# A change to a kernel

A Trainium2 kernel in Tile for eight cores. Each change is traced through the code before it is run; then its result is given, and at the end why.

## The inputs

From the reference program:

~~~python
D_MODEL = 1024
BATCH = 1
SEQ = 1024
DEPTH = 1
CHUNK = 64
D_MIX = D_MODEL
NORM_EPS = 1e-5
GLA_HEADS = 4
GLA_WIDTH = 3 * D_MIX // 8
GLA_DV = GLA_WIDTH // GLA_HEADS
GLA_DK = GLA_DV // 2
GLA_GATE_RANK = 16
GLA_GATE_TEMP = 16.0
RET_HEADS = 4
RET_WIDTH = 3 * D_MIX // 8
RET_DV = RET_WIDTH // RET_HEADS
RET_DK = RET_DV // 2
ROPE_BASE = 10000.0
S5_WIDTH = D_MIX - GLA_WIDTH - RET_WIDTH
S5_GROUP_DIM = 16
S5_GROUPS = S5_WIDTH // S5_GROUP_DIM
S5_STATE = 64
N_EXPERTS = 32
TOP_K = 4
D_FF = D_MODEL
SWIGLU_LIMIT = 7.0
SWIGLU_ALPHA = 1.702
EXPERT_BLOCK = 128
IN_SIZES = (GLA_HEADS * GLA_DK, GLA_HEADS * GLA_DK, GLA_WIDTH, GLA_WIDTH, GLA_GATE_RANK,
            RET_HEADS * RET_DK, RET_HEADS * RET_DK, RET_WIDTH, RET_WIDTH, S5_WIDTH)
IN_COLS = sum(IN_SIZES)
kernel_name = 'hybrid_gla_retnet_s5_moe_adaln'
_first_inputs = setup_float32
_narrow_inputs = setup_float32
~~~

The reference program's inputs, by name, type and shape, before any split over the cores:

~~~text
x: bfloat16 [1, 1024, 1024]
c: bfloat16 [1, 1024]
norm1_w: bfloat16 [1, 1024]
norm2_w: bfloat16 [1, 1024]
w_mod: bfloat16 [1, 1024, 6144]
b_mod: bfloat16 [1, 6144]
w_in: bfloat16 [1, 1024, 2576]
gla_w_a2: bfloat16 [1, 16, 192]
gla_b_a: bfloat16 [1, 192]
gla_norm_w: bfloat16 [1, 384]
ret_norm_w: bfloat16 [1, 384]
s5_a_re: bfloat16 [1, 16, 64]
s5_a_im: bfloat16 [1, 16, 64]
s5_log_dt: bfloat16 [1, 16]
s5_b_re: bfloat16 [1, 16, 64, 16]
s5_b_im: bfloat16 [1, 16, 64, 16]
s5_c_re: bfloat16 [1, 16, 16, 64]
s5_c_im: bfloat16 [1, 16, 16, 64]
s5_d: bfloat16 [1, 256]
s5_w_glu: bfloat16 [1, 256, 256]
s5_b_glu: bfloat16 [1, 256]
w_out: bfloat16 [1, 1024, 1024]
router_w: bfloat16 [1, 1024, 32]
router_b: bfloat16 [1, 32]
w_up: bfloat16 [1, 32, 1024, 2048]
b_up: bfloat16 [1, 32, 2048]
w_down: bfloat16 [1, 32, 1024, 1024]
b_down: bfloat16 [1, 32, 1024]
final_norm_w: bfloat16 [1024]
~~~

## The kernel

This version passes the check below. Parts that the changes do not touch are left out, as marked.

~~~python
import math
import numpy as np
# ... lines 3 to 8 stand in the diff
U32 = mybir.dt.uint32
ALU = mybir.AluOpType
ACTF = mybir.ActivationFunctionType
AX = mybir.AxisListType
GROUPS = [list(range(8))]
DBG = None
CAP = 256
NB = CAP // 128
EPS = 1e-5
ALPHA = 1.702
# ... lines 19 to 30 left out
def _const_tables():
# ... lines 32 to 35 left out
    for r in range(8):
# ... lines 37 to 40 left out
        for h in range(8):
            if h < 4:
                sc = np.exp(lg[h] * (t - 63))
            else:
                sc = np.exp(-lg[h - 4] * (t - 63)) * 48 ** -0.5
            rc[:, h, 0], rc[:, h, 1] = c * sc[:, None], c * sc[:, None]
            rs[:, h, 0], rs[:, h, 1] = -s * sc[:, None], s * sc[:, None]
# ... lines 48 to 60 left out
    def put(name, arr):
        arr = np.broadcast_to(np.asarray(arr, np.float64), (128, np.asarray(arr).shape[1]))
        cols[name] = (sum(p.shape[1] for p in parts), arr.shape[1])
        parts.append(arr)
    put("ident", np.eye(128))
    put("tp1", np.arange(1, 129)[None, :].astype(float))
    put("tri", ((k <= m).astype(float) - (k <= 63)) / 16.0)
    put("ends", np.concatenate([(k <= 63) / 16.0, (k > 63) / 16.0], 1))
    put("ustrict", (k < m).astype(float))
    put("causal", (k <= m).astype(float))
# ... lines 71 to 75 left out
    put("iota", 1 + np.arange(CAP)[None, :].astype(float))
    put("p", k.astype(float))
    put("glmask", (k // 16 % 2 == np.arange(2)[None, :]).astype(float))
    return core.astype(np.float32), np.concatenate(parts, 1).astype(np.float32), cols
def kernel(tc, ins, outs):
# ... lines 81 to 85 left out
    V, S, G, T = nc.vector, nc.scalar, nc.gpsimd, nc.tensor
    pid = nc.partition_id()
# ... lines 88 to 90 left out
    import contextlib
    es = contextlib.ExitStack()
    with es:
        big = es.enter_context(tc.sbuf_pool(name="big", bufs=1))
        cp = es.enter_context(tc.sbuf_pool(name="cst", bufs=1))
        ps = es.enter_context(tc.psum_pool(name="ps", bufs=8))
        dram = es.enter_context(tc.tile_pool(name="dram", bufs=1, space=bass.MemoryType.DRAM))
        UP = [0, 32768, 65536]
        DN = [131072, 147456, 98304, 114688]
        state = {"n": 0}
        def psum(shape, dt=F32):
            state["n"] += 1
# ... lines 103 to 108 stand in the diff
        man.enter_context(tc.manual_schedule())
        class _Mix:
            def tile(self, shape, dt, name):
                return mxp.tile(shape, dt, name=name)
        mx = _Mix()
        WM = 106752
        regions = {
            "ang": UP[1], "rot2": UP[1] + 8192, "COS": UP[1] + 16384, "SIN": UP[1] + 20480,
            "TC": UP[1] + 24576, "TS": UP[1] + 28672, "eB": DN[1], "zc": DN[1], "zs": DN[1] + 4096,
            "Bw": DN[1] + 8192,
        }
        NA, NVB = 30, 100
# ... lines 121 to 123 left out
        def vload(eng, dst, o, items):
            for nm, src, n in items:
                eng.dma_start(out=dst[o:o + n, :], in_=src[tuple(slice(None) for _ in src.shape)].flatten().rearrange("(a b) -> a b", b=128))
                vo[nm] = o
                o += n
        heavy = []
        def heavy_dma(out_ap, in_ap, after=None):
            i = nc.sync.dma_start(out=out_ap, in_=in_ap)
            sync = mybir.DependencyInfo(mybir.DependencyClass.Sync, mybir.DependencyReason.DATA)
            if len(heavy) >= 2:
                tc.add_manual_dep(i.ins, heavy[-2].ins.name, sync, reason="two weight pieces in flight")
            if after is not None:
                tc.add_manual_dep(i.ins, after.ins.name, sync, reason="the exchange goes first")
            heavy.append(i)
        mod = cp.tile([128, 8, 6], F32, name="mod")
        mod_cc = tc.collective(replica_groups=GROUPS, shared_outs=[mod[:]], sems=1)
        cc = mod_cc.__enter__()
        cst = cp.tile([128, cst_np.shape[1]], F32, name="cst")
        w_in_t = bt("w_in_t", [128, 8, 2576], BF, 65536)
        w_mod_t = bt("w_mod_t", [128, 8, 768], BF, WM)
        w_mod_d = ins["w_mod"][0].rearrange("(k p) c -> p k c", p=128)
# ... lines 145 to 147 left out
        x_t = cp.tile([128, 1024], BF, name="x_t")
# ... lines 149 to 153 left out
        nc.sync.dma_start(out=aimb[:], in_=ins["s5_a_im"][0])
        nc.sync.dma_start(out=w_mod_t[:, 4:8, :], in_=w_mod_d[:, 4:8, :])
        vload(nc.sync, vrA, 8, [("bmod", ins["b_mod"], 6), ("n1", ins["norm1_w"], 8), ("n2", ins["norm2_w"], 8)])
        nc.sync.dma_start(out=x_t[:], in_=ins["x"][0])
        nc.sync.dma_start(out=cst[:, 256:], in_=cst_dram[:, 256:])
        def C(name):
            o, n = CC[name]
            return cst[:, o:o + n]
        core_t = bt("core_t", [128, 800], F32, 125504)
        nc.gpsimd.dma_start(out=core_t[:], in_=core_dram[bass.ds(pid, 1), :, :].rearrange("o p f -> (o p) f"))
        bx = mx.tile([128, 16, 16], BF, name="bx")
        by = mx.tile([128, 16, 16], BF, name="by")
        bre = ins["s5_b_re"][0].rearrange("g p h -> p g h")
        bim = ins["s5_b_im"][0].rearrange("g p h -> p g h")
# ... lines 168 to 173 left out
        cre = ins["s5_c_re"][0].rearrange("(b g) h p -> (g h) b p", b=2)
        cim = ins["s5_c_im"][0].rearrange("(b g) h p -> (g h) b p", b=2)
        rwb = cp.tile([128, 8, 32], BF, name="rwb")
        rbb = cp.tile([128, 32], BF, name="rbb")
        w_in_d = ins["w_in"][0].rearrange("(k p) c -> p k c", p=128)
        for lo, hi in [(2320, 2576), (1152, 1552), (0, 384), (384, 768), (1552, 1936), (768, 1152), (1936, 2320)]:
            heavy_dma(w_in_t[:, :, lo:hi], w_in_d[:, :, lo:hi])
        wup, wdn = {}, {}
        def load_up(e, off, after=None):
            wup[e] = bt(f"wup{e}", [128, 8, 2048], BF, off)
            src = ins["w_up"][0, e].rearrange("(k p) c -> p k c", p=128)
            for q in range(4):
                heavy_dma(wup[e][:, 2 * q:2 * q + 2, :], src[:, 2 * q:2 * q + 2, :], after)
                after = None
        def load_dn(e, off, after=None):
            wdn[e] = bt(f"wdn{e}", [128, 8, 1024], BF, off)
            src = ins["w_down"][0, e].rearrange("(k p) c -> p k c", p=128)
            for q in range(2):
                heavy_dma(wdn[e][:, 4 * q:4 * q + 4, :], src[:, 4 * q:4 * q + 4, :], after)
                after = None
# ... lines 194 to 199 stand in the diff
            tmp = cp.tile([128, width], F32, name=f"rt{state['n']}", tag=f"rstd{width}")
            state["n"] += 1
            S.activation(tmp[:], ss, ACTF.Ln, bias=epst[:], scale=1.0 / n)
            S.activation(dst, tmp[:], ACTF.Exp, scale=-0.5)
        hpi = cp.tile([128, 1], F32, name="hpi")
        V.memset(hpi[:], math.pi / 2)
        S.preload_act_table_set("natural_log_exp_and_others")
        dt = mx.tile([16, 1], F32, name="dt")
        S.activation(dt[:], ldt[:], ACTF.Exp)
        S.preload_act_table_set("silu_and_others")
        vc_ps = psum([128, 8], BF)
        T.transpose(vc_ps[:], vrA[0:8, :], identb[0:8, 0:8])
# ... lines 212 to 214 left out
        S.activation(cond[:], vtc[:], ACTF.Silu)
# ... lines 216 to 224 left out
        par_ps = psum([128, 4, 16])
# ... lines 226 to 231 left out
        tp1 = C("tp1")
        tA = bt("tA", full, F32, regions["ang"])
        tI = bt("tI", full, I32, regions["rot2"])
        COS = bt("COS", full, BF, regions["COS"])
        SIN = bt("SIN", full, BF, regions["SIN"])
        eB = bt("eB", full, BF, regions["eB"])
# ... lines 238 to 283 left out
        inc = cc.remote_dma_broadcast_einops(mod[:], mod_mine[:], remote_sem=cc.sems[0], repeat="R p f -> S p R f")
        cc.wait_inc(cc.sems[0], inc, acquire=[mod[:]])
        mod_cc.__exit__(None, None, None)
        modf = mod[:].rearrange("p r f -> p (r f)")
        sh1, sc1, g1c, sh2, sc2, g2c = [modf[:, 8 * i:8 * i + 8] for i in range(6)]
# ... lines 289 to 354 left out
        for v, (i1, i2) in enumerate([(3, 6), (4, 7)]):
# ... lines 356 to 378 left out
        part = dram.tile([1024 + CAP, 1024], BF, name="part")
        zt2 = bt("zt2", [128, 1024], BF, 129024)
# ... lines 381 to 383 left out
        A2 = cp.tile([128, 8], F32, name="A2")
# ... lines 385 to 388 left out
        at = mx.tile([8, 128], F32, name="at")
        gd = dram.tile([48, 128], F32, name="gd")
        ad = dram.tile([8, 128], F32, name="ad")
# ... lines 392 to 397 left out
        rot2 = bt("rot2", full, F32, regions["rot2"])
# ... lines 399 to 435 left out
        pay_cc = tc.collective(replica_groups=GROUPS, shared_outs=[pall[:]], sems=1)
        cc = pay_cc.__enter__()
# ... lines 438 to 490 left out
        for hh in range(2):
            p = psum([128, 4, 128])
# ... lines 493 to 495 left out
            sc_ps.append(p)
        xe_ps = psum([128, 16])
        T.matmul(xe_ps[:], identf, ze2[:, 0], start=True, stop=False)
        T.matmul(xe_ps[:], C("jmat"), ze2[:, 1], start=False, stop=True)
        V.tensor_copy(pay[:, 194:210], xe_ps[:])
        cneg = bt("cneg", [128, 2, 2, 2, 64], BF, DN[1] + 6144)
# ... lines 502 to 507 left out
        G.tensor_tensor(sm2[:, :, 0:8], sexp[:, :, 0:8], msk.unsqueeze(1).to_broadcast(bsh), ALU.mult)
# ... lines 509 to 512 left out
        inc = cc.remote_dma_broadcast_einops(pall[:], pay[:], remote_sem=cc.sems[0], repeat="R p f -> S p R f")
        cc.wait_inc(cc.sems[0], inc, acquire=[pall[:]])
        pay_cc.__exit__(None, None, None)
        vload(nc.sync, vrB, 0, [("d", ins["s5_d"], 2), ("bglu", ins["s5_b_glu"], 2), ("bup", ins["b_up"], 64), ("bdn", ins["b_down"], 32)])
        order = [2, 0, 1, 3]
        load_up(order[0], UP[0])
        nc.sync.dma_start(out=gd[:], in_=gt[:])
        nc.sync.dma_start(out=ad[:], in_=at[:])
        nc.sync.dma_start(out=g1b[:], in_=gd[16:24, :].rearrange("a b -> (a b)").partition_broadcast(128))
        w_out_t = bt("w_out_t", [128, 8, 1024], BF, DN[0])
        w_out_d = ins["w_out"][0].rearrange("(k p) c -> p k c", p=128)
        for q in range(2):
            heavy_dma(w_out_t[:, 4 * q:4 * q + 4, :], w_out_d[:, 4 * q:4 * q + 4, :])
        wglu = bt("wglu", [128, 2, 256], BF, regions["Bw"] + 7168)
        nc.sync.dma_start(out=wglu[:], in_=ins["s5_w_glu"][0].rearrange("(k p) c -> p k c", p=128))
        nw = mx.tile([128, 768], BF, name="nw")
# ... lines 529 to 540 stand in the diff
        zc = bt("zc", full, BF, regions["ang"])
        zs = bt("zs", full, BF, regions["ang"] + 4096)
        V.tensor_tensor(zc[:], zsc[:], COS[:], ALU.mult)
        V.tensor_tensor(zs[:], zsc[:], SIN[:], ALU.mult)
        gs = bt("gs", [128, 768], F32, regions["Bw"] + 2048)
        for i in range(2):
            S.activation(gs[:, 384 * i:384 * i + 384], g_ps[i][:], ACTF.Silu)
        S.preload_act_table_set("gelu_apprx_tanh_and_others")
        PT = bt("PT", [128, 2, 4, 128], BF, regions["Bw"] + 5120)
        causal = C("causal")
        for hh in range(2):
            V.scalar_tensor_tensor(PT[:, hh], sc_ps[hh][:], 3.0e38, causal.unsqueeze(1).to_broadcast([128, 4, 128]), ALU.min, ALU.mult)
        vtB_ps = psum([128, NVB], BF)
        T.transpose(vtB_ps[:], vrB[:], identb[0:NVB, 0:NVB])
        cT_ps = psum([128, 4, 128], BF)
        for v in range(2):
            for hf in range(2):
                T.transpose(cT_ps[:, v * 2 + hf, :], cneg[:, v, hf].rearrange("p c q -> p (c q)"), identb[:])
        vt = cp.tile([128, NVB], F32, name="vt")
        S.activation(vt[:], vtB_ps[:], ACTF.Copy)
        vt1 = cp.tile([128, NVB], F32, name="vt1")
        S.activation(vt1[:], vtB_ps[:], ACTF.Identity, bias=1.0)
        def VC(nm, n):
            return vt[:, vo[nm]:vo[nm] + n]
# ... lines 565 to 569 left out
        TCt = bt("TCt", full, BF, regions["TC"])
        TSt = bt("TSt", full, BF, regions["TS"])
        V.tensor_tensor(TCt[:], eB[:], COS[:], ALU.mult)
        V.tensor_tensor(TSt[:], eB[:], SIN[:], ALU.mult)
        y_ps = [psum([128, 128]) for hf in range(2)]
        o_ps = [psum([128, 4, 96]) for hh in range(2)]
# ... lines 576 to 599 left out
        mskb = msk.unsqueeze(2).to_broadcast([128, 8, 2])
        G.tensor_tensor(Aq[:], pall[:, :, 192:194], mskb, ALU.mult)
        G.tensor_tensor(Aq[:], Aq[:], om[:].unsqueeze(2).to_broadcast([128, 8, 2]), ALU.add)
# ... lines 603 to 612 left out
        rs_ps = psum([128, 2, 96])
# ... lines 614 to 616 left out
        xp_ps = psum([128, 16])
        T.matmul(xp_ps[:], identf, uvr[:, 0], start=True, stop=False)
        T.matmul(xp_ps[:], C("jmat"), uvr[:, 1], start=False, stop=True)
        Sb = mx.tile([128, 4, 96], BF, name="Sb")
        S.activation(Sb[:, 2:4, :], rs_ps[:], ACTF.Copy)
        xp = mx.tile([128, 16], F32, name="xp")
        V.tensor_copy(xp[:], xp_ps[:])
        Cx = bt("Cx", [128, 2, 16, 32], BF, regions["zs"])
        V.tensor_tensor(Cx[:, 0], Cw[:, 0], xp[:].unsqueeze(2).to_broadcast([128, 16, 32]), ALU.mult)
        G.tensor_tensor(Cx[:, 1], Cw[:, 1], xp[:].unsqueeze(2).to_broadcast([128, 16, 32]), ALU.mult)
        dgg = bt("dgg", [128, 2, 7, 128], BF, regions["eB"])
        for pr in range(2):
            for s in range(7):
                V.tensor_scalar(dgg[:, pr, s, :], identb[:], W[:, s, pr:pr + 1], None, ALU.mult)
        yT = mx.tile([128, 2, 128], F32, name="yT")
        yb = mx.tile([128, 2, 128], BF, name="yb")
        for hf in range(2):
            y_mm(hf, True)
            V.scalar_tensor_tensor(yT[:, hf, :], uT[:, hf, :], VC("d", 2)[:, hf:hf + 1], y_ps[hf][:], ALU.mult, ALU.add)
            S.activation(yT[:, hf, :], yT[:, hf, :], ACTF.Gelu_apprx_tanh)
        S.preload_act_table_set("natural_log_exp_and_others")
        G.tensor_tensor(gs[:], gs[:], nw[:], ALU.mult)
        gst_ps = psum([128, 2, 96])
# ... lines 640 to 648 stand in the diff
            rr = slice(64 * hh, 64 * hh + 64)
            for pr in range(4):
                T.matmul(o_ps[hh][:, pr, :], qkT[rr, qi[pr], :], Sb[rr, pr, :], start=False, stop=(pr == 3))
        zg_ps = [psum([128, 128]) for hf in range(2)]
        for hf in range(2):
            for k in range(2):
                T.matmul(zg_ps[hf][:], wglu[:, k, 128 * hf:128 * hf + 128], yb[:, k, :], start=(k == 0), stop=(k == 1))
        for hf in range(2):
            V.tensor_scalar(sg[:, hf, :], zg_ps[hf][:], VC("bglu", 2)[:, hf:hf + 1], -43.0, ALU.add, ALU.max)
        mixed = bt("mixed", [128, 768], BF, regions["rot2"] + 6144)
        oc = bt("oc", [128, 2, 4, 96], F32, regions["ang"])
        osq = bt("osq", [128, 2, 4, 96], F32, regions["ang"] + 4096)
        mu = mx.tile([128, 2, 2], F32, name="mu")
        ms = mx.tile([128, 2, 4], F32, name="ms")
        for hh in range(2):
            S.activation(oc[:, hh, 0:2, :], o_ps[hh][:, 0:2, :], ACTF.Copy)
            V.tensor_reduce(mu[:, hh], o_ps[hh][:, 2:4, :], AX.X, ALU.add)
            V.tensor_scalar(mu[:, hh], mu[:, hh], -1.0 / 96.0, None, ALU.mult)
            V.tensor_tensor(oc[:, hh, 2:4, :], o_ps[hh][:, 2:4, :], mu[:, hh].unsqueeze(2).to_broadcast([128, 2, 96]), ALU.add)
# ... lines 668 to 670 left out
        rsd = mx.tile([128, 8], F32, name="rsd")
        rstd_of(rsd[:], ms[:].rearrange("p a b -> p (a b)"), 96.0, 8)
        for hf in range(2):
            S.activation(sg[:, hf, :], sg[:, hf, :], ACTF.Exp, scale=-1.0)
            S.activation(sg[:, hf, :], sg[:, hf, :], ACTF.Ln, bias=1.0)
            S.activation(sg[:, hf, :], sg[:, hf, :], ACTF.Exp, scale=-1.0)
        oc8 = oc[:].rearrange("p a b c -> p (a b) c")
        mx8 = mixed[:].rearrange("p (b a c) -> p a b c", a=2, c=96)
        gs8 = gs[:].rearrange("p (b a c) -> p a b c", a=2, c=96)
# ... lines 680 to 709 stand in the diff
            p = psum([128, 512])
# ... lines 711 to 728 stand in the diff
        for hf in range(2):
            p = psum([128, 4, 128])
# ... lines 731 to 753 stand in the diff
        lg = mo.tile([128, 32], F32, name="lg")
        V.scalar_tensor_tensor(lg[:], lg_ps[:], rs2[:], rconst[:], ALU.mult, ALU.add)
        dbg("lg", lg[:])
# ... lines 757 to 762 stand in the diff
        gsum = mo.tile([128, 1], F32, name="gsum")
        S.activation(ge[:], mv[:, 0:4], ACTF.Exp, bias=nm[:], accum_out=gsum[:])
        mif = mo.tile([128, 8], F32, name="mif")
        V.tensor_copy(mif[:], mi[:])
        iof = C("iota")[:, 0:32]
# ... lines 768 to 799 stand in the diff
        V.tensor_scalar(Mb[:, 0:8, :], gm[:], 0.0, None, ALU.is_gt)
        pos_ps = psum([128, 9, 4])
        T.matmul(pos_ps[:], ustb[:], Mb[:], start=True, stop=False)
# ... lines 803 to 814 stand in the diff
                    n = eng.value_load(cnt_i[0:1, e:e + 1], min_val=1, max_val=CAP)
# ... lines 816 to 826 stand in the diff
                V.tensor_scalar(oh[:, t, :], iotab[:], pos[:, t, e:e + 1], None, ALU.is_equal)
            yield
            inv_ps = psum([128, NB, 5])
# ... lines 830 to 850 stand in the diff
                V.tensor_scalar(iv[:, b, 0:1], C("p"), float(1024 + 128 * b), None, ALU.add)
                V.scalar_tensor_tensor(idf[:, sl], dm[:, sl], iv[:, b, 0:1], idf[:, sl], ALU.mult, ALU.add)
            V.tensor_copy(si[:], idf[:])
            jobs[e] = gate, si, xg
        def fetch(e, xg):
            XT = wk.tile([128, 8, CAP], BF, name=f"XT{e}", tag="XT")
            for b in range(NB):
                p = psum([128, 8, 128], BF)
                for k in range(8):
                    T.transpose(p[:, k, :], xg[b][:, 128 * k:128 * k + 128], identb[:])
                if b == 0:
                    V.tensor_copy(XT[:, :, 0:128], p[:])
                else:
                    S.activation(XT[:, :, 128:256], p[:], ACTF.Copy)
# ... lines 865 to 870 stand in the diff
                pp = []
                for c in (f, f + 8):
                    p = psum([128, CAP])
                    for k in range(8):
                        T.matmul(dyn(p[:], T, de), wup[e][:, k, 128 * c:128 * c + 128], dyn(XT[:, k, :], T, de), start=(k == 0), stop=(k == 7))
# ... lines 876 to 885 stand in the diff
                pp = [psum([128, CAP]) for _ in range(4)]
                for ks in (range(7), range(7, 8)):
                    for c in range(4 * q, 4 * q + 4):
                        for k in ks:
                            T.matmul(dyn(pp[c % 4][:], T, de), wdn[e][:, k, 128 * c:128 * c + 128], dyn(act[:, k, :], T, de), start=(k == 0), stop=(k == 7))
                for c in range(4 * q, 4 * q + 4):
                    p = pp[c % 4]
                    if c % 2:
                        S.activation(dyn(yTt[:, c, :], S, de), dyn(p[:], S, de), ACTF.Identity, bias=bg2[:, e, c:c + 1], scale=g2s[:, c:c + 1])
                    else:
                        V.tensor_scalar(dyn(yTt[:, c, :], V, de), dyn(p[:], V, de), g2s[:, c:c + 1], bg2[:, e, c:c + 1], ALU.mult, ALU.add)
        def deliver(e, gate, si):
            for b in range(NB):
                p = psum([128, 8, 128], BF)
                for c in range(8):
                    T.transpose(p[:, c, :], yTt[:, c, 128 * b:128 * b + 128], identb[:])
                yb2 = wk.tile([128, 1024], BF, name=f"yb{e}_{b}", tag="yb2")
                if False:
# ... lines 904 to 960 stand in the diff
~~~

## The check

Each version is built for the chip and then run in the instruction-level simulator with its race detector on. The run must end, and the outputs must be finite and agree with the reference within bounds. A version can fail by a data race, a semaphore race, a deadlock, NaN or inf, wrong values, a read of memory that it has not written, or a refusal by the build. The simulator fills memory that was never written with NaN and refuses most reads of bytes that still belong to an earlier tile. Tile gives a tile its slot at its first write; tiles of one tag take their slots in the order in which the code first writes them, while other ready work may be reordered; a deadlock over slots is found when the kernel is built.

## Change 1, to the kernel above

~~~diff
--- before.py
+++ after.py
@@ -3,6 +3,8 @@
 import concourse.bass as bass
 import concourse.tile as tile
 from concourse import mybir
+from concourse.libnrt import TRN2_NUM_CORES_PER_NODE, PhysicalAddress
+from concourse.replica_groups import get_dma_mask_from_physical, logical_to_physical_core_id
 F32 = mybir.dt.float32
 BF = mybir.dt.bfloat16
 I32 = mybir.dt.int32
@@ -103,6 +105,10 @@
             return ps.tile(shape, dt, name=f"ps{state['n']}", tag="ps")
         def bt(name, shape, dt, off):
             return big.tile(shape, dt, name=name, offset=off)
+        def warm(n):
+            p = psum([128, 512])
+            for _ in range(n):
+                T.matmul(p[:], identb[:], wide, start=True, stop=True)
         mix_es = contextlib.ExitStack()
         mxp = mix_es.enter_context(tc.sbuf_pool(name="mix", bufs=1))
         man = contextlib.ExitStack()
@@ -194,6 +200,7 @@
         identb = cp.tile([128, 128], BF, name="identb")
         V.tensor_copy(identb[:], C("ident"))
         identf = C("ident")
+        wide = identb[:].unsqueeze(1).to_broadcast([128, 4, 128])
         epst = cp.tile([128, 1], F32, name="epst")
         V.memset(epst[:], EPS)
         def rstd_of(dst, ss, n, width):
@@ -529,12 +536,8 @@
         nc.sync.dma_start(out=nw[:, 0:384], in_=ins["gla_norm_w"][0].partition_broadcast(128))
         nc.sync.dma_start(out=nw[:, 384:768], in_=ins["ret_norm_w"][0].partition_broadcast(128))
         load_up(order[1], UP[2])
-        load_dn(order[0], DN[2])
         G.memset(zt2[:], 0.0)
-        for t in range(4):
-            heavy_dma(part[256 * t:256 * t + 256, :].rearrange("(a p) f -> p a f", p=128), zt2[:].unsqueeze(1).to_broadcast([128, 2, 1024]))
         fnw = cp.tile([128, 1024], BF, name="fnw")
-        nc.sync.dma_start(out=fnw[:], in_=ins["final_norm_w"][:].partition_broadcast(128))
         for g in range(16):
             S.activation(eB[:, g, :], tp1, ACTF.Exp, scale=al[:, g:g + 1])
         S.preload_act_table_set("silu_and_others")
@@ -640,9 +643,31 @@
         for pr in range(2):
             for s in range(7):
                 T.matmul(gst_ps[:, pr, :], dgg[:, pr, s, :], pallb[:, s, 96 * pr:96 * pr + 96], start=(s == 0), stop=(s == 6))
+        A2b = bt("A2b", [128, 1024], F32, regions["COS"])
+        sh2r = bt("sh2r", [128, 1024], F32, regions["SIN"])
+        nc.sync.dma_start(out=A2b[:], in_=ad[:].rearrange("a b -> (a b)").partition_broadcast(128))
+        nc.sync.dma_start(out=sh2r[:], in_=gd[24:32, :].rearrange("a b -> (a b)").partition_broadcast(128))
+        load_dn(order[0], DN[2])
+        def zero(t, after=None):
+            heavy_dma(part[256 * t:256 * t + 256, :].rearrange("(a p) f -> p a f", p=128), zt2[:].unsqueeze(1).to_broadcast([128, 2, 1024]), after)
+        zero(0)
+        zero(1)
         for pr in range(2):
             V.tensor_scalar(Sb[:, pr, :], gst_ps[:, pr, :], emd[:, pr, 0:1], None, ALU.mult)
         V.tensor_copy(yb[:], yT[:])
+        rconst = cp.tile([128, 32], F32, name="rconst")
+        rwf = mx.tile([128, 8, 32], F32, name="rwf")
+        rwa = cp.tile([128, 8, 32], F32, name="rwa")
+        G.tensor_copy(rwf[:], rwb[:])
+        G.tensor_tensor(rwa[:], rwf[:], A2[:].unsqueeze(2).to_broadcast([128, 8, 32]), ALU.mult)
+        sh2b = bt("sh2b", [128, 8, 128], F32, regions["TC"])
+        G.tensor_copy(sh2b[:], sh2.unsqueeze(2).to_broadcast([128, 8, 128]))
+        iotab = cp.tile([128, CAP], BF, name="iotab")
+        G.tensor_copy(iotab[:], C("iota"))
+        ustb = cp.tile([128, 128], BF, name="ustb")
+        G.tensor_copy(ustb[:], C("ustrict"))
+        onesb = cp.tile([128, 128], BF, name="onesb")
+        G.memset(onesb[:], 1.0)
         mixT = bt("mixT", [128, 8, 128], BF, regions["rot2"] + 4096)
         sg = mx.tile([128, 2, 128], F32, name="sg")
         for hh in range(2):
@@ -680,30 +705,23 @@
         for hh in range(2):
             for b in range(4):
                 V.scalar_tensor_tensor(mx8[:, hh, b], oc[:, hh, b], rsd[:, 4 * hh + b:4 * hh + b + 1], gs8[:, hh, b], ALU.mult, ALU.mult)
+        rc_ps = psum([128, 32])
+        for k in range(8):
+            T.matmul(rc_ps[:], sh2b[:, k, :], rwf[:, k, :], start=(k == 0), stop=(k == 7))
+        warm(6)
         mT_ps = psum([128, 6, 128], BF)
         for k in range(6):
             T.transpose(mT_ps[:, k, :], mixed[:, 128 * k:128 * k + 128], identb[:])
         V.tensor_copy(mixT[:, 0:3, :], mT_ps[:, 0:3, :])
         S.activation(mixT[:, 3:6, :], mT_ps[:, 3:6, :], ACTF.Copy)
         V.tensor_tensor(mixT[:, 6:8, :], yT[:], sg[:], ALU.mult)
+        V.tensor_tensor(rconst[:], rc_ps[:], rbb[:], ALU.add)
         dbg("mixT", mixT[:])
-        rwf = mx.tile([128, 8, 32], F32, name="rwf")
-        rwa = cp.tile([128, 8, 32], F32, name="rwa")
-        G.tensor_copy(rwf[:], rwb[:])
-        G.tensor_tensor(rwa[:], rwf[:], A2[:].unsqueeze(2).to_broadcast([128, 8, 32]), ALU.mult)
-        sh2b = bt("sh2b", [128, 8, 128], F32, regions["TC"])
-        G.tensor_copy(sh2b[:], sh2.unsqueeze(2).to_broadcast([128, 8, 128]))
-        iotab = cp.tile([128, CAP], BF, name="iotab")
-        G.tensor_copy(iotab[:], C("iota"))
-        ustb = cp.tile([128, 128], BF, name="ustb")
-        G.tensor_copy(ustb[:], C("ustrict"))
-        onesb = cp.tile([128, 128], BF, name="onesb")
-        G.memset(onesb[:], 1.0)
+        xall = dram.tile([1024, 1024], BF, name="xall")
+        gall = bt("gall", [128, 8, 32], F32, UP[1] + 7168)
+        row_cc = tc.collective(replica_groups=GROUPS, shared_outs=[xall[:], gall[:]], sems=2)
+        cc = row_cc.__enter__()
         x1 = cp.tile([128, 1024], F32, name="x1")
-        A2b = bt("A2b", [128, 1024], F32, regions["COS"])
-        sh2r = bt("sh2r", [128, 1024], F32, regions["SIN"])
-        nc.sync.dma_start(out=A2b[:], in_=ad[:].rearrange("a b -> (a b)").partition_broadcast(128))
-        nc.sync.dma_start(out=sh2r[:], in_=gd[24:32, :].rearrange("a b -> (a b)").partition_broadcast(128))
         op = []
         for hf in range(2):
             sl = slice(512 * hf, 512 * hf + 512)
@@ -711,18 +729,12 @@
             for k in range(8):
                 T.matmul(p[:], mixT[:, k, :], w_out_t[:, k, sl], start=(k == 0), stop=(k == 7))
             op.append(p)
-        rc_ps = psum([128, 32])
-        for k in range(8):
-            T.matmul(rc_ps[:], sh2b[:, k, :], rwf[:, k, :], start=(k == 0), stop=(k == 7))
-        rconst = cp.tile([128, 32], F32, name="rconst")
         V.tensor_tensor(x1[:, 0:512], op[0][:], g1b[:, 0:512], ALU.mult)
         G.tensor_tensor(x1[:, 0:512], x1[:, 0:512], x_t[:, 0:512], ALU.add)
         V.tensor_tensor(x1[:, 512:1024], op[1][:], g1b[:, 512:1024], ALU.mult)
         V.tensor_tensor(x1[:, 512:1024], x1[:, 512:1024], x_t[:, 512:1024], ALU.add)
-        V.tensor_tensor(rconst[:], rc_ps[:], rbb[:], ALU.add)
         dbg("x1", x1[:])
         mix_es.close()
-        load_dn(order[1], DN[1])
         mo = es.enter_context(tc.sbuf_pool(name="moe", bufs=1, reuse_waits="tile"))
         x1T = bt("x1T", [128, 8, 128], F32, DN[3])
         xps = []
@@ -731,23 +743,21 @@
             for k in range(4):
                 T.transpose(p[:, k, :], x1[:, (4 * hf + k) * 128:(4 * hf + k + 1) * 128], identf)
             xps.append(p)
-        V.tensor_copy(x1T[:, 0:4, :], xps[0][:])
-        V.tensor_copy(x1T[:, 4:8, :], xps[1][:])
         ss2 = mo.tile([128, 1], F32, name="ss2")
         sq2 = bt("sq2", [128, 1024], BF, DN[3] + 12288)
         ss2h = mo.tile([128, 2], F32, name="ss2h")
         for hf in range(2):
             S.activation(sq2[:, 512 * hf:512 * hf + 512], x1[:, 512 * hf:512 * hf + 512], ACTF.Square, accum_out=ss2h[:, hf:hf + 1])
+        V.tensor_copy(x1T[:, 0:4, :], xps[0][:])
+        S.activation(x1T[:, 4:8, :], xps[1][:], ACTF.Copy)
         V.tensor_tensor(ss2[:], ss2h[:, 0:1], ss2h[:, 1:2], ALU.add)
         rs2 = mo.tile([128, 1], F32, name="rs2")
         rstd_of(rs2[:], ss2[:], 1024.0, 1)
-        x1n = mo.tile([128, 1024], BF, name="x1n")
+        x1n = bt("x1n", [128, 1024], BF, regions["rot2"])
         h2f = bt("h2f", [128, 1024], F32, regions["TS"])
         hs = [slice(0, 512), slice(512, 1024)]
         V.scalar_tensor_tensor(h2f[:, hs[0]], x1[:, hs[0]], rs2[:], A2b[:, hs[0]], ALU.mult, ALU.mult)
         G.tensor_tensor(x1n[:, hs[0]], h2f[:, hs[0]], sh2r[:, hs[0]], ALU.add)
-        V.scalar_tensor_tensor(h2f[:, hs[1]], x1[:, hs[1]], rs2[:], A2b[:, hs[1]], ALU.mult, ALU.mult)
-        V.tensor_tensor(x1n[:, hs[1]], h2f[:, hs[1]], sh2r[:, hs[1]], ALU.add)
         lg_ps = psum([128, 32])
         for k in range(8):
             T.matmul(lg_ps[:], x1T[:, k, :], rwa[:, k, :], start=(k == 0), stop=(k == 7))
@@ -757,6 +767,7 @@
         mv = mo.tile([128, 8], F32, name="mv")
         mi = mo.tile([128, 8], U32, name="mi")
         V.max_with_indices(mv[:], mi[:], lg[:])
+        V.scalar_tensor_tensor(h2f[:, hs[1]], x1[:, hs[1]], rs2[:], A2b[:, hs[1]], ALU.mult, ALU.mult)
         nm = mo.tile([128, 1], F32, name="nm")
         V.tensor_scalar(nm[:], mv[:, 0:1], -1.0, None, ALU.mult)
         ge = mo.tile([128, 4], F32, name="ge")
@@ -768,32 +779,22 @@
         V.tensor_scalar(mif[:], mif[:], 1.0, None, ALU.add)
         sel = mo.tile([128, 4, 32], F32, name="sel")
         V.tensor_tensor(sel[:], iof.unsqueeze(1).to_broadcast([128, 4, 32]), mif[:, 0:4].unsqueeze(2).to_broadcast([128, 4, 32]), ALU.is_equal)
+        V.tensor_tensor(x1n[:, hs[1]], h2f[:, hs[1]], sh2r[:, hs[1]], ALU.add)
         V.reciprocal(gsum[:], gsum[:])
         V.tensor_scalar(ge[:], ge[:], gsum[:], None, ALU.mult)
         V.tensor_tensor(sel[:], sel[:], ge[:].unsqueeze(2).to_broadcast([128, 4, 32]), ALU.mult)
         gd32 = mo.tile([128, 32], F32, name="gd32")
         V.tensor_reduce(gd32[:], sel[:].rearrange("p q e -> p e q"), AX.X, ALU.add)
-        xall = dram.tile([1024, 1024], BF, name="xall")
-        gall = mo.tile([128, 8, 32], F32, name="gall")
-        with tc.collective(replica_groups=GROUPS, shared_outs=[xall[:], gall[:]], sems=2) as cc:
-            i1 = cc.remote_dma_broadcast_einops(xall[:], x1n[:], remote_sem=cc.sems[0], repeat="R p f -> S (R p) f")
-            gls = []
-            for q in range(2):
-                gls.append([bt(f"{nm}{q}", [128, CAP], F32, DN[3] + o + 1024 * q) for nm, o in (("g", 0), ("l", 2048), ("s", 12288))])
-                for t in gls[-1][1:]:
-                    G.memset(t[:], 0.0)
-            yTt = bt("yTt", [128, 8, CAP], BF, DN[3] + 8192)
-            G.memset(yTt[:], 0.0)
-            Mb = mo.tile([128, 9, 4], BF, name="Mb")
-            G.memset(Mb[:, 8, :], 0.0)
-            vals = mo.tile([128, 8, 4, 5], BF, name="vals")
-            for t in range(8):
-                G.memset(vals[:, t, :, 0], float(t))
-            G.tensor_copy(vals[:, :, :, 1].rearrange("p t j -> p (t j)"), C("p").to_broadcast([128, 32]))
-            G.memset(vals[:, :, :, 4], 1.0)
-            i2 = cc.remote_dma_broadcast_einops(gall[:], gd32[:], remote_sem=cc.sems[1], repeat="R p f -> S p R f")
-            cc.wait_inc(cc.sems[1], i2, acquire=[gall[:]])
-            cc.wait_inc(cc.sems[0], i1, acquire=[xall[:]])
+        i2 = cc.remote_dma_broadcast_einops(gall[:], gd32[:], remote_sem=cc.sems[1], repeat="R p f -> S p R f")
+        i1 = cc.remote_dma_broadcast_einops(xall[:], x1n[:], remote_sem=cc.sems[0], repeat="R p f -> S (R p) f")
+        Mb = mo.tile([128, 9, 4], BF, name="Mb")
+        G.memset(Mb[:, 8, :], 0.0)
+        vals = mo.tile([128, 8, 4, 5], BF, name="vals")
+        for t in range(8):
+            G.memset(vals[:, t, :, 0], float(t))
+        G.tensor_copy(vals[:, :, :, 1].rearrange("p t j -> p (t j)"), C("p").to_broadcast([128, 32]))
+        G.memset(vals[:, :, :, 4], 1.0)
+        cc.wait_inc(cc.sems[1], i2, acquire=[gall[:]])
         gm = mo.tile([128, 8, 4], F32, name="gm")
         V.tensor_copy(gm[:], gall[:, :, bass.ds(pid * 4, 4)])
         dbg("gm", gm[:])
@@ -803,12 +804,22 @@
         for t in range(8):
             T.matmul(pos_ps[:, t + 1:9, :], onesb[:], Mb[:, t:t + 1, :].to_broadcast([128, 8 - t, 4]), start=False, stop=(t == 7))
         pos = mo.tile([128, 8, 4], F32, name="pos")
-        V.scalar_tensor_tensor(pos[:], pos_ps[:, 0:8, :], 1.0, Mb[:, 0:8, :], ALU.add, ALU.mult)
+        placed = V.scalar_tensor_tensor(pos[:], pos_ps[:, 0:8, :], 1.0, Mb[:, 0:8, :], ALU.add, ALU.mult)
         V.tensor_copy(vals[:, :, :, 2], gm[:])
         V.tensor_tensor(vals[:, :, :, 3], gm[:], vals[:, :, :, 2], ALU.subtract)
         cnt_i = mo.tile([128, 4], I32, name="cnt_i")
         V.tensor_scalar(cnt_i[:], pos_ps[:, 8, :], 1.0, float(CAP), ALU.max, ALU.min)
+        zero(2, placed)
         wk = es.enter_context(tc.sbuf_pool(name="wk", bufs=2))
+        gls = []
+        for q in range(2):
+            gls.append([bt(f"{nm}{q}", [128, CAP], F32, DN[3] + o + 1024 * q) for nm, o in (("g", 0), ("l", 2048), ("s", 12288))])
+        yTt = bt("yTt", [128, 8, CAP], BF, DN[3] + 8192)
+        def clear():
+            for q in range(2):
+                for t in gls[q][1:]:
+                    G.memset(t[:], 0.0)
+            G.memset(yTt[:], 0.0)
         def regs():
             for e in range(4):
                 for eng in (T, V, S, G):
@@ -816,11 +827,18 @@
                     eng.move_shape([eng.shape_register(e)], [[(1, n)]])
         def dyn(ap, eng, e):
             return ap if e is None else ap.shape_from_register(eng.shape_register(e))
+        a7 = mo.tile([128, 1], F32, name="a7")
+        G.memset(a7[:], 7.0 * ALPHA)
+        bneg = mo.tile([128, 32], F32, name="bneg")
+        G.tensor_scalar(bneg[:].rearrange("p (e f) -> p e f", e=4), VC("bup", 64).rearrange("p (e f) -> p e f", e=4)[:, :, 0:8], -1.0, 7.0, ALU.mult, ALU.add)
         g2s = mo.tile([128, 8], F32, name="g2s")
         G.tensor_scalar(g2s[:], g2c, 1.0 / ALPHA, None, ALU.mult)
         bg2 = mo.tile([128, 4, 8], F32, name="bg2")
         G.tensor_tensor(bg2[:], VC("bdn", 32).rearrange("p (e c) -> p e c", e=4), g2c.unsqueeze(1).to_broadcast([128, 4, 8]), ALU.mult)
         gathers = []
+        def rows_here():
+            cc.wait_inc(cc.sems[0], i1, acquire=[xall[:]])
+            row_cc.__exit__(None, None, None)
         def find(e):
             oh = bt(f"oh{e}", [128, 8, CAP], BF, DN[3] + 4096)
             for t in range(8):
@@ -830,21 +848,23 @@
             for b in range(NB):
                 for t in range(8):
                     T.matmul(inv_ps[:, b, :], oh[:, t, 128 * b:128 * b + 128], vals[:, t, e, :], start=(t == 0), stop=(t == 7))
-            iv = wk.tile([128, NB, 5], F32, name=f"iv{e}", tag="iv")
+            iv = wk.tile([128, NB, 5], F32, name=f"iv{e}", tag="iv", bufs=4)
             V.tensor_copy(iv[:], inv_ps[:])
-            idf = wk.tile([128, NB], F32, name=f"idf{e}", tag="idf")
+            idf = wk.tile([128, NB], F32, name=f"idf{e}", tag="idf", bufs=4)
             V.scalar_tensor_tensor(idf[:], iv[:, :, 0], 128.0, iv[:, :, 1], ALU.mult, ALU.add)
-            gi = wk.tile([128, NB], U32, name=f"gi{e}", tag="gi")
+            gi = wk.tile([128, NB], U32, name=f"gi{e}", tag="gi", bufs=4)
             V.tensor_copy(gi[:], idf[:])
             xg = []
+            if not gathers:
+                rows_here()
             for b in range(NB):
-                t = wk.tile([128, 1024], BF, name=f"xg{e}_{b}", tag="xg")
+                t = wk.tile([128, 1024], BF, name=f"xg{e}_{b}", tag="xg", bufs=4)
                 gathers.append(nc.gpsimd.indirect_dma_start(out=t[:], out_offset=None, in_=xall[:], in_offset=bass.IndirectOffsetOnAxis(gi[:, b:b + 1], 0)))
                 xg.append(t)
-            gate = wk.tile([128, NB], F32, name=f"gate{e}", tag="gate")
+            gate = wk.tile([128, NB], F32, name=f"gate{e}", tag="gate", bufs=4)
             V.tensor_tensor(gate[:], iv[:, :, 2], iv[:, :, 3], ALU.add)
-            si = wk.tile([128, NB], U32, name=f"si{e}", tag="si")
-            dm = wk.tile([128, NB], F32, name=f"dm{e}", tag="dm")
+            si = wk.tile([128, NB], U32, name=f"si{e}", tag="si", bufs=4)
+            dm = wk.tile([128, NB], F32, name=f"dm{e}", tag="dm", bufs=4)
             V.tensor_scalar(dm[:], iv[:, :, 4], -1.0, 1.0, ALU.mult, ALU.add)
             for b in range(NB):
                 sl = slice(b, b + 1)
@@ -865,6 +885,9 @@
             return XT
         def up(e, XT, de, hooks):
             act = wk.tile([128, 8, CAP], BF, name=f"act{e}", tag="act")
+            def join(f):
+                g, l, s = gls[f % 2]
+                V.scalar_tensor_tensor(act[:, f, :], l[:], -6.0, s[:], ALU.max, ALU.mult)
             for f in range(8):
                 if f in hooks:
                     hooks[f]()
@@ -876,10 +899,12 @@
                     pp.append(p)
                 bcol = vo["bup"] + 16 * e
                 g, l, s = gls[f % 2]
-                V.tensor_scalar(dyn(g[:], V, de), dyn(pp[0][:], V, de), vt[:, bcol + f:bcol + f + 1], 7.0, ALU.add, ALU.min)
-                S.activation(dyn(s[:], S, de), dyn(g[:], S, de), ACTF.Silu, scale=ALPHA)
+                S.activation(dyn(g[:], S, de), dyn(pp[0][:], S, de), ACTF.Relu, scale=-1.0, bias=bneg[:, 8 * e + f:8 * e + f + 1])
+                S.activation(dyn(s[:], S, de), dyn(g[:], S, de), ACTF.Silu, scale=-ALPHA, bias=a7[:])
                 V.tensor_scalar(dyn(l[:], V, de), dyn(pp[1][:], V, de), vt1[:, bcol + 8 + f:bcol + 9 + f], 8.0, ALU.add, ALU.min)
-                V.scalar_tensor_tensor(act[:, f, :], l[:], -6.0, s[:], ALU.max, ALU.mult)
+                if f:
+                    join(f - 1)
+            join(7)
             return act
         def down(e, act, de):
             for q in range(2):
@@ -904,57 +929,93 @@
                     V.tensor_scalar(yb2[:], p[:].rearrange("p c q -> p (c q)"), gate[:, b:b + 1], None, ALU.mult)
                 else:
                     S.activation(yb2[:], p[:].rearrange("p c q -> p (c q)"), ACTF.Copy, scale=gate[:, b:b + 1])
-                nc.gpsimd.indirect_dma_start(out=part[:], out_offset=bass.IndirectOffsetOnAxis(si[:, b:b + 1], 0), in_=yb2[:], in_offset=None, compute_op=ALU.add)
+                sc = nc.gpsimd.indirect_dma_start(out=part[:], out_offset=bass.IndirectOffsetOnAxis(si[:, b:b + 1], 0), in_=yb2[:], in_offset=None, compute_op=ALU.add)
+                for o in scat[:b]:
+                    tc.declare_no_dep(sc.ins, o.ins, reason="other rows")
+                if b == 0:
+                    for o in scat:
+                        tc.add_manual_dep(sc.ins, o.ins.name, mybir.DependencyInfo(mybir.DependencyClass.Sync, mybir.DependencyReason.DATA), reason="same rows")
+                    scat.clear()
+                scat.append(sc)
         jobs = {}
+        scat = []
         for _ in find(order[0]):
             pass
-        load_up(order[2], UP[1], gathers[-1])
+        warm(10)
+        for _ in find(order[1]):
+            pass
+        clear()
+        zero(3, gathers[1])
+        load_dn(order[1], DN[1])
+        load_up(order[2], UP[1])
         load_dn(order[2], DN[0])
+        nc.sync.dma_start(out=fnw[:], in_=ins["final_norm_w"][:].partition_broadcast(128))
         S.preload_act_table_set("silu_and_others")
         regs()
         XT = fetch(order[0], jobs[order[0]][2])
         for i, e in enumerate(order):
             hooks = {}
-            if i + 1 < 4:
-                seek = find(order[i + 1])
+            if i:
+                hooks[1] = lambda p=order[i - 1]: deliver(p, *jobs[p][0:2])
+            if i + 2 < 4:
+                seek = find(order[i + 2])
                 hooks[2] = lambda seek=seek: next(seek)
-                hooks[5] = lambda seek=seek: [None for _ in seek]
+                hooks[4] = lambda seek=seek: [None for _ in seek]
             act = up(e, XT, e, hooks)
             if i == 0:
                 load_up(order[3], UP[0])
             if i == 3:
                 red8 = bt("red8", [128, 8, 1024], BF, UP[1])
-                oall = bt("oall", [128, 8, 1024], BF, UP[1] + 16384)
-                end_cc = tc.collective(replica_groups=GROUPS, shared_outs=[red8[:], oall[:]], sems=4)
+                oall = bt("oall", [128, 7, 1024], BF, UP[1] + 16384)
+                G.memset(oall[:], 0.0)
+                end_cc = tc.collective(replica_groups=GROUPS, shared_outs=[red8[:], oall[:]], sems=3)
                 cc = end_cc.__enter__()
                 S.preload_act_table_set("natural_log_exp_and_others")
+            if i + 1 < 4:
+                XT = fetch(order[i + 1], jobs[order[i + 1]][2])
             down(e, act, e)
             if i == 0:
                 load_dn(order[3], DN[2])
-            if i + 1 < 4:
-                XT = fetch(order[i + 1], jobs[order[i + 1]][2])
-            deliver(e, *jobs[e][0:2])
+        deliver(order[3], *jobs[order[3]][0:2])
         inc = [cc.remote_dma_broadcast_einops(red8[:, :, hs[h]], part[0:1024, hs[h]], remote_sem=cc.sems[h], rearrange="R (S p) f -> S p R f") for h in range(2)]
+        for o in scat:
+            for t in cc.triggers:
+                tc.add_manual_dep(t.ins, o.ins.name, mybir.DependencyInfo(mybir.DependencyClass.Sync, mybir.DependencyReason.DATA), reason="the partial rows")
         x2 = bt("x2", [128, 1024], F32, DN[1])
         sq3 = bt("sq3", [128, 1024], BF, DN[1] + 4096)
         fin = bt("fin", [128, 1024], BF, DN[1] + 6144)
         ss3 = mo.tile([128, 2], F32, name="ss3")
         rs3 = mo.tile([128, 1], F32, name="rs3")
+        warm(34)
         sp = [psum([128, 512]) for _ in range(2)]
         for h in range(2):
             cc.wait_inc(cc.sems[h], inc[h], acquire=[red8[:, :, hs[h]]])
-            for r in range(8):
-                T.matmul(sp[h][:], identb[:], red8[:, r, hs[h]], start=(r == 0), stop=(r == 7))
+            for r in range(6):
+                T.matmul(sp[h][:], identb[:], red8[:, r, hs[h]], start=(r == 0), stop=(r == 5))
+            for r in (6, 7):
+                V.tensor_tensor(x1[:, hs[h]], red8[:, r, hs[h]], x1[:, hs[h]], ALU.add)
             V.tensor_tensor(x2[:, hs[h]], sp[h][:], x1[:, hs[h]], ALU.add)
             S.activation(sq3[:, hs[h]], x2[:, hs[h]], ACTF.Square, accum_out=ss3[:, h:h + 1])
         V.tensor_tensor(ss3[:, 0:1], ss3[:, 0:1], ss3[:, 1:2], ALU.add)
         rstd_of(rs3[:], ss3[:, 0:1], 1024.0, 1)
         for h in range(2):
             V.scalar_tensor_tensor(fin[:, hs[h]], x2[:, hs[h]], rs3[:], fnw[:, hs[h]], ALU.mult, ALU.mult)
-        inc = [cc.remote_dma_broadcast_einops(oall[:, :, hs[h]], fin[:, hs[h]], remote_sem=cc.sems[2 + h], repeat="R p f -> S p R f") for h in range(2)]
-        for h in range(2):
-            cc.wait_inc(cc.sems[2 + h], inc[h], acquire=[oall[:, :, hs[h]]])
+        for arm in tc.SwitchCoreId([mybir.EngineType.Pool], n=TRN2_NUM_CORES_PER_NODE):
+            rank = arm.logical % 8
+            if rank:
+                to = logical_to_physical_core_id(arm.logical - rank)
+                pa = PhysicalAddress.from_phys(to)
+                cc.remote_dma(
+                    oall[:, rank - 1, :], fin[:], remote_sem=cc.sems[2], pid=pa.pnc, routing_id=pa.rid,
+                    dma_engine_mask=get_dma_mask_from_physical(int(arm), to))
+            else:
+                cc.wait_entry_barrier(synchronizes=[oall[:]])
+                n = 0
+                for r in range(1, 8):
+                    n += get_dma_mask_from_physical(logical_to_physical_core_id(arm.logical + r), int(arm)).bit_count()
+                cc.wait_inc(cc.sems[2], n, acquire=[oall[:]])
+        nc.sync.dma_start(out=out[0, 0:128, :], in_=fin[:])
         end_cc.__exit__(None, None, None)
         for h in range(2):
-            nc.sync.dma_start(out=out[0].rearrange("(r p) f -> p r f", p=128)[:, :, hs[h]], in_=oall[:, :, hs[h]])
+            nc.sync.dma_start(out=out[0, 128:1024, :].rearrange("(r p) f -> p r f", p=128)[:, :, hs[h]], in_=oall[:, :, hs[h]])
         man.close()
~~~

### Trace

1. The diff in its order:
   - imports.
   - `warm(n)`: one "ps" tile and n matmuls, with `wide` as a step-0 view of `identb`.
   - `load_dn(order[0], DN[2])`, the zero DMAs and `fnw` move later.
   - `A2b`, `sh2r`, `rwf`, `rwa`, `sh2b`, the constants and `rc_ps`/`rconst` move earlier.
   - `xall`, `gall` (now at UP[1]+7168) and `row_cc` open before the output projection.
   - `x1n` moves to rot2, and the second half of h2 is interleaved.
   - exchange order swaps, with the `xall` wait in `rows_here`.
   - `clear()`, `bneg`, `a7`.
   - wk tags go to 4 bufs.
   - `up` gains a delayed `join`.
   - scatters get hand-written dependencies.
   - `fetch` and `deliver` move.
   - the last reduction is 6 PE rows plus 2 vector rows.
   - the final exchange goes to rank 0 only, through `SwitchCoreId`.

2. `warm`: 4 × 128 = 512 fp32 columns is 2 KiB, one bank. Every matmul has `start=True`, so nothing accumulates on stale bits; the Trainium skill's PSUM page limits one output to one bank, and this meets it. `identb` is written by `V.tensor_copy` before any call. Nobody reads the tile, so its slot frees after its last matmul.

3. Do the fixed-offset tiles overlap live data?
   - `oc` takes UP[1]+0..3072, `osq` +4096..7168, `gall` 8·32·4 = 1024 bytes at +7168..8192.
   - `zs` spanned +4096..8192, and `osq` already reuses part of it.
   - `x1n` takes +8192..10240; `mixT` begins at +12288 and `mixed` at +14336.
   - `A2b` and `sh2r` take 4096 bytes each at +16384 and +20480, `sh2b` +24576, `h2f` +28672.

   These are disjoint. Earlier tenants (COS, SIN, TCt) have their printed readers earlier; the `y_mm` body is left out, but its last printed call precedes these writes.

4. Moved constants: `rwa` needs `A2` and `rwb`, both earlier. `rwf` is in the mix pool, and its last reader `rc_ps` precedes `mix_es.close()`. `rconst` is written after the `mT_ps` copies and read by `lg`. PSUM there: `o_ps` and `zg_ps` already have readers queued ahead, so `rc_ps`, the warm tile, `mT_ps` and two `op` tiles fit 8 slots.

5. Can `zt2` be overwritten before `zero(2)` and `zero(3)`? It lies at 129024..131072. DN[3] = 114688; `s0`/`s1` end at 114688+14336 = 129024, `sq2` at the same byte, `yTt` at 126976. It stays intact. `core_t` ends at 128704, also below it.

6. Can the sync queue block itself? `zero(2, placed)` waits for the V write of `pos`, which needs `gall`. That needs gates on all cores, hence `w_out_t`, `A2b` and `sh2r`, all issued before it. `zero(3, gathers[1])` waits for gathers fed by `xall` through Pool. No later sync DMA is needed for either. The cycle does not exist.

7. Row exchange: `i2` sends `gd32`, then `i1` sends `x1n`, whose second half is written by V before `gd32`. Pool waits `sems[1]` before `gm`. `rows_here` runs once, since `gathers` is empty only at the first `find`, and waits `sems[0]` before the first gather. `cc` still names the row collective, because `end_cc` opens at i == 3. Dropping `gathers[-1]` from `load_up(order[2], UP[1])` leaves `gall` and `x1n` guarded as tracked tiles; their reader and sender are traced before it.

8. Expert slots: `find(order[0])` and `find(order[1])` fill four `xg` slots. At i = 0, `find(order[2])` at f = 4 takes the slots freed by `fetch(order[0])`. At i = 1, `find(order[3])` follows `fetch(order[1])`, which is before `down(0)`. `gate`, `si` and `iv` have four buffers for four experts. `jobs[order[2]]` exists before its fetch at the end of i = 1. `XT` and `act` with two buffers each have their earlier readers queued ahead.

9. `up`: x is the gate pre-activation. g = relu(7 − b − x) = 7 − min(x+b, 7), and Silu(−α·g + 7α) gives Silu(α·min). `bneg` index 8e+f matches the first 8 of each 16 bias columns. f = 0: no join. f = 1: join(0) reads set 0 while set 1 was just written. f = 2 rewrites set 0 after that join. join(7) follows the loop. `l` and `s` are cleared in full; `g` is read only over the length just written.

10. `deliver(i−1)` runs at f = 1 of expert i and `down(i)` rewrites `yTt` only after `up(i)`; the last delivery follows the loop. The PE reads of `yTt` therefore precede its next write.

11. Do unordered accumulating scatters lose additions? The skill's DMA page says an accumulate beside another access of the same bytes can lose a write. For one expert, b = 0 and b = 1 hold different token ranks, so different real rows; padding goes to 1024+p and 1152+p, also disjoint. Trip e = 0: `scat` is empty, b = 1 declared free of b = 0. Trip e = 1: b = 0 gets Sync edges to both old scatters, `scat` is cleared, and b = 1 issues behind that wait on Pool. The final triggers get edges to both last scatters. The declared independence matches the rows.

12. Final sum: `sp` takes r = 0..5, V adds r = 6 and 7 into `x1`, then `x2` joins them. V reads at most one PSUM input. All eight rows are counted once.

13. Final gather: `oall` is 7·1024·2 = 14336 bytes at UP[1]+16384, beside `red8`'s 16384. The memset is before `end_cc` enters, so it precedes readiness. Rank r writes slot r−1; rank 0 waits for the sum of mask bits over r = 1..7. The builder's per-transfer increment is not printed; popcount is consistent with the skill's +1 per participating engine. `sems[2]` has only these increments and this one wait. Rank 0's rows 0..127 come from `fin`, rows 128 on from slots 0..6.

14. Ranks 1 to 7 now write their own `fin` and zeros instead of the full output. Is that compared? The check's text does not say which cores' outputs it reads; the memset keeps those bytes defined. This remains an open risk.

15. Space: wk gains two `xg` slots (4096 bytes) and small tiles; mo loses `x1n` and `gall` (3072). Growth is about 1.2 KiB.

16. The riskiest new access is the remote write into rank 0's `oall`, closed by `cc.wait_inc(cc.sems[2], n, acquire=[oall[:]])`. The unordered scatters close on disjoint rows. No certain fault was found; a pass is forecast, with the rank-0-only output and the unseen increment count as reservations.

Verdict before the run: it passes the check (chance of passing: 68 in 100).

### Result

The version passed the check.

## Why change 1 passed

A near version deadlocked:

~~~text
concourse.bass_interp.DeadlockException: Deadlock detected!
Tile x1n_1021 (needed by I-1024, InstTensorTensor from kernel.py::754) is waiting for a slot of tag 'offset=129024 bytes=2048 bufs=1 align_bytes=32' of pool 'big' (bufs=1); all of that tag's slots are held by zt2_413.
If the tiles on a line above must be live at the same time, raise bufs= for their tag or give some of them another tag.
If tiles on the same bytes must be live at the same time, give one of them other bytes, for example with offset= or a larger ring window.
[cut]
~~~

From that version to this one (the hunks that bear on the fault; 9 others are left out):

~~~diff
--- before.py
+++ after.py
@@ -647,7 +649,24 @@
         nc.sync.dma_start(out=sh2r[:], in_=gd[24:32, :].rearrange("a b -> (a b)").partition_broadcast(128))
         load_dn(order[0], DN[2])
+        def zero(t, after=None):
+            heavy_dma(part[256 * t:256 * t + 256, :].rearrange("(a p) f -> p a f", p=128), zt2[:].unsqueeze(1).to_broadcast([128, 2, 1024]), after)
+        zero(0)
+        zero(1)
         for pr in range(2):
             V.tensor_scalar(Sb[:, pr, :], gst_ps[:, pr, :], emd[:, pr, 0:1], None, ALU.mult)
         V.tensor_copy(yb[:], yT[:])
+        rconst = cp.tile([128, 32], F32, name="rconst")
+        rwf = mx.tile([128, 8, 32], F32, name="rwf")
+        rwa = cp.tile([128, 8, 32], F32, name="rwa")
+        G.tensor_copy(rwf[:], rwb[:])
+        G.tensor_tensor(rwa[:], rwf[:], A2[:].unsqueeze(2).to_broadcast([128, 8, 32]), ALU.mult)
+        sh2b = bt("sh2b", [128, 8, 128], F32, regions["TC"])
+        G.tensor_copy(sh2b[:], sh2.unsqueeze(2).to_broadcast([128, 8, 128]))
+        iotab = cp.tile([128, CAP], BF, name="iotab")
+        G.tensor_copy(iotab[:], C("iota"))
+        ustb = cp.tile([128, 128], BF, name="ustb")
+        G.tensor_copy(ustb[:], C("ustrict"))
+        onesb = cp.tile([128, 128], BF, name="onesb")
+        G.memset(onesb[:], 1.0)
         mixT = bt("mixT", [128, 8, 128], BF, regions["rot2"] + 4096)
         sg = mx.tile([128, 2, 128], F32, name="sg")
@@ -748,5 +754,5 @@
         rs2 = mo.tile([128, 1], F32, name="rs2")
         rstd_of(rs2[:], ss2[:], 1024.0, 1)
-        x1n = bt("x1n", [128, 1024], BF, DN[3] + 14336)
+        x1n = bt("x1n", [128, 1024], BF, regions["rot2"])
         h2f = bt("h2f", [128, 1024], F32, regions["TS"])
         hs = [slice(0, 512), slice(512, 1024)]
@@ -799,9 +805,10 @@
             T.matmul(pos_ps[:, t + 1:9, :], onesb[:], Mb[:, t:t + 1, :].to_broadcast([128, 8 - t, 4]), start=False, stop=(t == 7))
         pos = mo.tile([128, 8, 4], F32, name="pos")
-        V.scalar_tensor_tensor(pos[:], pos_ps[:, 0:8, :], 1.0, Mb[:, 0:8, :], ALU.add, ALU.mult)
+        placed = V.scalar_tensor_tensor(pos[:], pos_ps[:, 0:8, :], 1.0, Mb[:, 0:8, :], ALU.add, ALU.mult)
         V.tensor_copy(vals[:, :, :, 2], gm[:])
         V.tensor_tensor(vals[:, :, :, 3], gm[:], vals[:, :, :, 2], ALU.subtract)
         cnt_i = mo.tile([128, 4], I32, name="cnt_i")
         V.tensor_scalar(cnt_i[:], pos_ps[:, 8, :], 1.0, float(CAP), ALU.max, ALU.min)
+        zero(2, placed)
         wk = es.enter_context(tc.sbuf_pool(name="wk", bufs=2))
         gls = []
@@ -938,5 +953,4 @@
         S.preload_act_table_set("silu_and_others")
         regs()
-        warm(8)
         XT = fetch(order[0], jobs[order[0]][2])
         for i, e in enumerate(order):
~~~

The riskiest place is the set of bytes given to `x1n`. `zt2` occupies offset 129024, 2048 bytes, and stays live until the last zero DMA. That DMA is `zero(3, gathers[1])`, which waits for a gather from `xall`, and `xall` is filled from `x1n`. So `x1n` must not need `zt2`'s bytes.

The line that keeps this right is `x1n = bt("x1n", [128, 1024], BF, regions["rot2"])`. `rot2` is UP[1] + 8192, so `x1n` takes 40960 to 43008, clear of `zt2`, of `gall` (39936 to 40960) and of `mixT` (from 45056).

The near version wrote `DN[3] + 14336`, which is 114688 + 14336 = 129024: exactly `zt2`'s slot. At the places shown it has none of `zero(0)`, `zero(1)` and `zero(2, placed)`; its own zero DMAs are in hunks left out. The first write of `x1n` waited for `zt2`, which still held the slot. The message names that slot, `x1n_1021` and `zt2_413`. The route through the gathers can be read in the version that passed, at `zero(3, gathers[1])`; the near version's lines for it are not printed.

The rule comes from the message and the code: a tile at a fixed offset waits for the last use of the tiles written earlier on its bytes. Zeroing early alone would not close it, since `zero(2, placed)` and `zero(3, gathers[1])` still follow `x1n`.

On a chip. No chip run of this version is shown, and a pass in the simulator leaves that open.

The trace in hindsight. Steps 3, 5 and 6 decided it: separate bytes for `x1n`, `zt2` left intact, no cycle on the sync queue.

Step 13 is incomplete, "`sems[2]` has only these increments and this one wait": `wait_inc` only declares a count. The arm for rank 0 announces n, the others nothing, and the join pads them to the largest; readers of `oall` after the switch wait for that. The popcount rested on a guess, which the clean simulator run supports.

Step 7's "Pool waits `sems[1]` before `gm`" is false: by default no engine is held; the V read of `gall` waits through `acquire=[gall[:]]`. In the same way `rows_here` does not itself wait for `sems[0]`: the gathers that read `xall` do, through `acquire=[xall[:]]`.

Step 8 misplaces a call: the fetch of `order[2]` stands between `up` and `down` of i = 1, not at its end; `jobs[order[2]]` exists by then all the same.

Step 15 is false in "about 1.2 KiB": two more `xg` slots are 4096 bytes and the moved tiles are 3072, so 1.0 KiB before the small tiles. Padded to 32 bytes, `a7`, `bneg` and two more slots for each of `iv`, `idf`, `gi`, `gate`, `si` and `dm` add 608 bytes, which makes about 1.6 KiB.

The pass settles step 14's doubt for this check.

To carry over. When a fixed-offset tile is moved, or the last reader of the tile on its bytes is delayed, check whether that reader waits, even through a remote exchange and a gather, for data made from the new tile.
